# A change to a kernel

A Trainium2 kernel in raw Bass. Each change is traced through the code before it is run; then its result is given, and at the end why.

## The inputs

From the reference program:

~~~python
D_MODEL = 1024
BATCH = 1
SEQ = 256
DEPTH = 1
D_FF = 2816
PLE_DIM = 256
HG_HEADS = 4
HG_KDIM = 128
HG_VDIM = 128
HG_FDIM = HG_HEADS * HG_KDIM
HG_WIDTH = HG_HEADS * HG_VDIM
CHUNK = 64
MLA_HEADS = 4
Q_LORA = 256
KV_LORA = 128
NOPE_DIM = 128
ROPE_DIM = 64
V_DIM = 128
QK_DIM = NOPE_DIM + ROPE_DIM
MLA_WIDTH = MLA_HEADS * V_DIM
QBLOCK = 128
ROPE_THETA = 10000.0
MIX_WIDTH = HG_WIDTH + MLA_WIDTH
IN_SIZES = (HG_FDIM, HG_FDIM, HG_WIDTH, HG_WIDTH, Q_LORA, KV_LORA, ROPE_DIM)
IN_WIDTH = sum(IN_SIZES)
EPS = 1e-6
POOL_GROUPS = 4
POOL_WINDOWS = (2, 4, 8, 16)
POOL_GROUP_W = 128
POOL_W = POOL_GROUPS * POOL_GROUP_W
POOL_OUT_GROUP_W = D_MODEL // POOL_GROUPS
ATTN_HEADS = 16
HEAD_DIM = 64
ATTN_W = ATTN_HEADS * HEAD_DIM
Q_BLOCK = 128
N_BRANCH = 2
IN_W = POOL_W + 3 * ATTN_W + ATTN_HEADS + N_BRANCH * D_MODEL
PEER_HEADS = 8
N_KEYS = 128
N_EXPERTS = N_KEYS * N_KEYS
PEER_HALF = 128
PEER_KEY_DIM = 2 * PEER_HALF
PEER_TOPK = 16
TOK_CHUNK = 128
N_MOD = 6
def setup_inputs(seed=0):
    out = dict(first_inputs(seed))
    for name, value in second_inputs(seed + 1).items():
        if name != "x":
            out[name + "_2"] = value
    return out
def setup_inputs(seed=0):
    import zlib
    import numpy as np
    out = dict(_drawn_inputs(seed))
    spreads = {}
    factors = {'ln_ffn1': 4.16,
     'ln_mix': 2.889,
     'hg_out_norm': 4.942,
     'q_a_norm': 8.0,
     'kv_a_norm': 7.815,
     'ln_ffn2': 5.098,
     'ln_ple': 64.0,
     'norm1_g_2': 4.739,
     'pool_scale_2': 6.008,
     'norm2_g_2': 31.832,
     'final_g_2': 7.905}
    for name, (base, spread) in spreads.items():
        noise = np.random.default_rng([zlib.crc32(name.encode()), seed]).standard_normal(out[name].shape)
        drawn = base * np.exp(spread * noise) if base else spread * noise
        out[name] = __import__('jax').numpy.asarray(drawn.astype(out[name].dtype))
    for name, factor in factors.items():
        out[name] = (out[name] * factor).astype(out[name].dtype)
    return out
~~~

## The kernel

This version passes the check below. Parts that the changes do not touch are left out, as marked.

~~~python
from contextlib import ExitStack
import numpy as np
import concourse.bass as bass
from concourse import mybir
P = 128
T = 256
TB = T // P
D = 1024
C = D // P
FF = 2816
FC = FF // P
FB = FF // T
# ... lines 13 to 16 left out
AD = 64
PH = 8
NK = 128
TK = 16
EPS = 1e-6
# ... lines 22 to 24 left out
TILES = 4
BANKS = 4
# ... lines 27 to 52 left out
S_PLE = S_DOWN2 + C
S_IN2 = S_PLE + 4
N_IN2 = 22
S_OUT2 = S_IN2 + N_IN2
S_PQ = S_OUT2 + 4
S_END = S_PQ + PH
DOWN_SLOTS = C * FC // (2 * C)
def weight_slot(n):
    return n + (DOWN_SLOTS - C) * ((n >= S_IN) + (n >= S_PLE))
W_END = weight_slot(S_END)
def tiles_after(n):
    for first in (S_DOWN1, S_DOWN2):
        if first <= n < first + C:
            return 2 * weight_slot(first) + -(-FC * (n - first + 1) // C)
# ... lines 67 to 73 stand in the diff
    return tile % 2 == 0 and not busy
def low_part(tile):
    mine = on_vector(tile)
    return "low_dve" if mine else "low_pool", sum(on_vector(t) == mine for t in range(tile + 1))
# ... lines 78 to 114 left out
class Chain:
# ... lines 116 to 123 left out
    def apart(self):
        self.eng.sem_inc(self.waited, 1)
# ... lines 126 to 130 left out
def program(nc, a, out):
    with ExitStack() as ctx:
        sems = {}
        def S(name):
            if name not in sems:
                sems[name] = ctx.enter_context(nc.semaphore(name))
            return sems[name]
        def sb(name, shape, dt=F32):
            return ctx.enter_context(nc.sbuf_tensor(name, shape, dt))
        ps = ctx.enter_context(nc.psum_tensor("ps", [P, 8, 512], F32))
# ... lines 141 to 150 left out
        sq = sb("sq", [P, C, T])
        ones = sb("ones", [P, P])
        zeros = sb("zeros", [P, P])
        pT = sb("pT", [P, 2, T])
        eps = sb("eps", [P, 2])
        mod = sb("mod", [P, 6 * C])
        coef = sb("coef", [P, 4 * C])
# ... lines 158 to 163 left out
        std = sb("std", [P, 2, T])
# ... lines 165 to 188 left out
        def V(name, j=0, n=1):
            lo = VEC[name][0] + j
            return vec[:, lo:lo + n]
# ... lines 192 to 214 left out
        csq, osq, ostd = sq[:, 0:3, :], sq[:, 0:HH, :], sq[:, HH:C, :]
# ... lines 216 to 218 left out
        va = m["va"].rearrange("p (b n) -> p b n", b=TB)
        mixed = sq
        s = carve([("qp", AH * T), ("kp", AH * T), ("v", TB * D), ("ga", C * T), ("gb", C * T),
# ... lines 222 to 224 left out
        v2 = s["v"].rearrange("p (b n) -> p b n", b=TB)
        ga, gb = heads(s["ga"], C), heads(s["gb"], C)
# ... lines 227 to 233 left out
        e = carve([("qT", 4 * T), ("rows", 6 * 2 * D), ("h2", TB * D), ("junk", D), ("wk", 3 * 256), ("oh", 2 * 256),
                   ("vals", FEW * 64), ("sel", 32), ("few", FEW * 96)])
        qT = heads(e["qT"], 4)
        h2 = e["h2"].rearrange("p (b n) -> p b n", b=TB)
        gtrow, fgrow = small[:, PH * 512:PH * 512 + D], e["qT"]
        gtb = inv_count[:, :, :].rearrange("p g t -> p (g t)").rearrange("p (c t) -> p c t", c=C)
        rows_a = heads(e["rows"], 6)
        out_rows = h[:, :, :].rearrange("p c t -> p (c t)").rearrange("p (b n) -> p b n", b=TB)
# ... lines 242 to 247 stand in the diff
            hd = i % 4
            return pr[:, hd * P:(hd + 1) * P] if i < 4 else pr[:, 512 + hd * T:512 + (hd + 1) * T]
        def blocks(ap):
            return ap.rearrange("p (k n) -> p k n", k=C)
        def buffer(s):
            if s < 6:
                return rows_a[:, s, :]
            if s < 8:
                return ring[:, (weight_slot(S_PQ) + s - 6) % RAW, :]
# ... lines 257 to 283 left out
        def _(sp):
            def row(src, at):
                return src[at, :, :] if isinstance(at, int) else src[bass.ds(at, 1), :, :].rearrange("a p n -> p (a n)")
            def load(slot, turn=0):
                r, src = slot % RAW, row(a["w"], turn + slot)
                if slot >= RAW:
                    for t in range(2):
                        name, n = low_part(2 * (slot - RAW) + t)
                        sp.wait_ge(S(name), turn + n)
                        if not isinstance(turn, int):
                            sp.sem_inc(S("sp_waited"), 1)
# ... lines 295 to 341 left out
            sp.wait_ge(S("tiles_done"), tiles_after(S_OUT))
# ... lines 343 to 362 left out
            sp.dma_start(out[P:T, 512:D], out_rows[:, 1, 512:D]).then_inc(S("stored"), 16)
            sp.wait_ge(S("stored"), 16 * 3)
        @block.tensor
        def _(pe):
            mm = nc.tensor.matmul
            def bank(n, turn=0):
                if n >= BANKS:
                    pe.wait_ge(S("banks_freed"), turn + (n - BANKS + 1))
# ... lines 371 to 375 left out
            def features(n, turn=0, split_at=None, between=None, halves=(0, 1)):
                r = bank(n, turn)
                for t in halves:
# ... lines 379 to 381 left out
                    for k in range(C):
                        if split_at is not None and t == 0:
                            pe.wait_ge(S("high_x"), split_at * C + k + 1)
                        mm(to, hi[:, k, :], nh[:, k, :], start=(k == 0), stop=False)
                        mm(to, lo[:, k, :], nh[:, k, :], start=False, stop=False)
                    for k in range(C):
                        if split_at is not None and t == 0:
                            pe.wait_ge(S("low_x"), split_at * C + k + 1)
                        last = mm(to, hi[:, k, :], nl[:, k, :], start=False, stop=(k == C - 1))
                    last.then_inc(S("tiles_done"), 1)
                    if between and t == 0:
                        between()
            def tokens(n):
                r = bank(n)
                tile = 2 * weight_slot(n)
                split_tile(tile)
                split_tile(tile + 1)
                at = tile % TILES
                hi, lo = (w[:, at:at + 2, :].rearrange("p t (k n) -> p t k n", k=C) for w in (whi, wlo))
                for b in range(TB):
# ... lines 402 to 407 left out
                last.then_inc(S("tiles_done"), 2)
            def modulation(n, turn=0):
                pe.wait_ge(S("mod_summed"), turn + (n + MOD_RING))
                for j in range(2 * MOD_RING):
                    to = ps[:, 7, 2 * n + j:2 * n + j + 1] if isinstance(turn, int) else \
                        ps[:, 7, bass.ds(turn * 2 + (2 * n + j), 1)]
                    last = mm(to, mod_sum[:, j // 2, (j % 2) * P:(j % 2 + 1) * P], ones[:, 0:1], start=True, stop=True)
                last.then_inc(S("mod_read"), 1)
# ... lines 416 to 434 stand in the diff
                pe.wait_ge(S("root_inverted"), m + 1)
                for b in range(TB):
                    last = mm(ps[:, 4, T + b * P:T + (b + 1) * P], rinv[:, b:b + 1].to_broadcast([P, P]), ident,
                              start=True, stop=True, skip_group_check=True)
                last.then_inc(S("spread"), 1)
            def swiglu(n, mod, blocks_before, m, split_at):
                turns = FB // 2
                features(n, split_at=split_at)
                for j in range(1, 4):
                    features(n + j)
                with pe.Fori(1, turns) as i:
                    for j in range(4):
                        features(n + j, i * 4)
                        if j == 1:
                            modulation(mod - MOD_RING, i * 2)
# ... lines 450 to 452 left out
                for j in range(C):
                    r = bank(first + j)
                    to = ps[:, r, 0:T]
                    for k in range(FC):
# ... lines 457 to 459 left out
                        tile = 2 * weight_slot(first) + at // C
# ... lines 461 to 466 left out
                        if w == C - 1:
                            last.then_inc(S("tiles_done"), 1)
                    if j == 0:
                        modulation(mod + (turns - 1) * MOD_RING)
                    if j == 6:
                        modulation(mod + turns * MOD_RING)
                    if j >= 2:
                        square_sum(m, j - 2)
                square_sum(m, C - 2)
                square_sum(m, C - 1)
# ... lines 477 to 487 stand in the diff
                    last = mm(ps[:, 7, T + b * P:T + (b + 1) * P], rinv[:, TB + b:TB + b + 1].to_broadcast([P, P]), ident,
                              start=True, stop=True, skip_group_check=True)
                last.then_inc(S("plain_spread"), 1)
# ... lines 491 to 504 stand in the diff
                    bank(slot + 4)
                    for r in opened:
                        open_sums(r)
# ... lines 508 to 518 stand in the diff
                for hd in range(4):
                    score(hd, 0, ps[:, 5, hd * P:(hd + 1) * P])
                for hd in range(4):
                    last = score(hd, 1, ps[:, 6 + hd // 2, (hd % 2) * T:(hd % 2 + 1) * T])
                last.then_inc(S("scores_ready"), 1)
            def turn_probs(n, at):
# ... lines 525 to 530 left out
                for b in range(TB):
# ... lines 532 to 544 left out
            keep_busy(36, bank=5)
# ... lines 546 to 568 left out
            def latent_sums():
# ... lines 570 to 573 left out
                mm(to[:, 1, :], ones[:, :], csq[:, 2, :], start=True, stop=True).then_inc(S("latent_ready"), 1)
# ... lines 575 to 640 left out
            pe.wait_ge(S("banks_freed"), S_OUT)
# ... lines 642 to 655 left out
            pe.wait_ge(S("banks_freed"), S_OUT)
# ... lines 657 to 663 left out
            def hg_sums():
                pe.wait_ge(S("hg_squared"), 1)
                for j in range(2):
                    last = mm(ps[:, 2 + j, :], ones[:, :], osq[:, 2 * j:2 * j + 2, :], start=True, stop=True)
# ... lines 668 to 684 left out
            for c in range(4, C):
                ple_product(c, bank=(c - 4) // 2)
            keep_busy(12, bank=4)
            turn_probs(0, m)
            values(0, mla_value)
            pe.wait_ge(S("attended_read"), 1)
            pe.wait_ge(S("hg_gated"), 1)
# ... lines 692 to 698 stand in the diff
                for k in range(C):
                    last = mm(ps[0:96, 5, 0:T], wf[:, k, :], sq[:, k, :], start=(k == 0), stop=(k == C - 1))
                last.then_inc(S("forget_ready"), 1)
            for base, step in ((S_IN2, features), (S_IN2 + 4, features), (S_IN2 + 8, tokens)):
                for j in range(4):
                    if base == S_IN2 and j == 0:
                        step(base, split_at=5)
                    else:
                        step(base + j)
                    if base == S_IN2 and j == 1:
# ... lines 709 to 730 left out
            def fa_values(group):
                if group == 0:
                    pe.wait_ge(S("banks_freed"), S_IN2 + 12)
# ... lines 734 to 748 left out
            pe.wait_ge(S("banks_freed"), S_IN2 + 8)
# ... lines 750 to 830 left out
            def turn_around(src, n):
# ... lines 832 to 834 left out
                elif turned == 1:
                    pe.wait_ge(S("banks_freed"), S_PQ + 1)
# ... lines 837 to 844 left out
            def turn_residual():
                pe.wait_ge(S("banks_freed"), S_END)
# ... lines 847 to 864 left out
            for step, n in tensor_order():
# ... lines 866 to 869 left out
                if step == "query" and n == 1:
                    query(1, lambda: first_scores(1))
                    for part in range(2):
                        turn_around(sq, part)
# ... lines 874 to 876 left out
                if step == "query" and n >= 2:
                    query(n, lambda: key_scores(n - 1))
                    if n == 2:
                        for part in range(2, 4):
                            turn_around(sq, part)
# ... lines 882 to 889 left out
        def _(act):
# ... lines 891 to 894 left out
            act.dma_start(posi[:, :], a["pos"].partition_broadcast(ROPE).rearrange("p a t -> p (a t)")
                          ).then_inc(S("pos_landed"), 16)
            def square(m, c):
                if m == 0:
# ... lines 899 to 912 stand in the diff
                act.wait_ge(S("sum_ready"), m + 1)
                fn(std[:, 0, 0:TB], ps[:, 4, 0:T:P], ACT.Sqrt, bias=eps[:, 1:2] if m == 4 else eps[:, 0:1], scale=1.0 / D
                   ).then_inc(S("std_ready"), 1)
            def shift(k, first):
                for c in range(C if k == 0 else 0):
                    act.wait_ge(S("scaled"), c + 1)
                    fn(nh[:, c, :], sq[:, c, :], ACT.Identity, bias=mod[:, first + c:first + c + 1]
                       ).then_inc(S("high_x"), 1)
                if k == 0:
                    act.wait_ge(S("low_x"), 6 * C)
                for c in range(C):
                    act.wait_ge(S("scaled"), k * C + c + 1)
                    fn(sq[:, c, :], sq[:, c, :], ACT.Identity, bias=mod[:, first + c:first + c + 1]
                       ).then_inc(S("shifted"), 1)
            def high(tile, turn=0):
                slot = tile // 2
                if tile % 2 == 0:
                    act.wait_ge(S(f"landed{slot % RAW}"), turn * (16 // RAW) + 16 * (slot // RAW + 1))
                if tile >= TILES:
                    act.wait_ge(S("tiles_done"), turn * 2 + (tile - TILES + 1))
                at = (tile % 2) * TILE
                fn(whi[:, tile % TILES, :], ring[:, slot % RAW, at:at + TILE], ACT.Copy).then_inc(S("high_w"), 1)
            tile = 0
            def highs(n, turn=0):
                nonlocal tile
                while tile < min(n, 2 * weight_slot(S_PQ)):
                    high(tile, turn)
                    tile += 1
            def product(n, turn=0):
                highs(tiles_after(n) + TILES, turn)
                act.wait_ge(S("tiles_done"), turn * 2 + tiles_after(n))
            def high_x(c, x=sq):
# ... lines 945 to 950 left out
            fn(std[:, 1, 0:1], eps[:, 0:1], ACT.Sqrt)
# ... lines 952 to 961 left out
            def sines():
                act.wait_ge(S("angle"), 1)
                own(fn(sin[:, :], ang[:, 0, :], ACT.Sin))
                fn(cos[:, :], ang[:, 0, :], ACT.Sin, scale=0.5).then_inc(S("sines"), 1)
            def gate(n, b, before, turn=0):
                product(n, turn)
                if not (isinstance(b, int) and b + before == 0):
                    act.wait_ge(S("low_gu"), b + before)
                fn(silu[:, :, :], pair(n % BANKS), ACT.Silu).then_inc(S("silu_ready"), 1)
                product(n + 1, turn)
                act.wait_ge(S("banks_freed"), turn + n + 2)
                fn(gh[:, 2 * b:2 * b + 2, :] if isinstance(b, int) else gh[:, bass.ds(b * 2, 2), :],
                   silu[:, :, :], ACT.Copy).then_inc(S("high_gu"), 1)
            def swiglu(n, before):
                nonlocal tile
                turns = FB // 2
                gate(n, 0, before)
                gate(n + 2, 1, before)
                tile -= 8
                with act.Fori(1, turns) as i:
                    gate(n, i * 2, before, i * 4)
                    gate(n + 2, i * 2 + 1, before, i * 4)
                tile += 8 * (turns - 1)
                gate(n + 4 * turns, 2 * turns, before)
            swiglu(S_FFN1, 0)
            for c in range(C):
                square(1, c)
                if c == 4:
                    bounds_exp()
                if c == 5:
                    sines()
# ... lines 993 to 1000 stand in the diff
            act.wait_ge(S("banks_freed"), S_IN)
            for j in range(2):
                product(S_IN + j)
                fn(heads(m["b1"], HH)[:, 2 * j:2 * j + 2, :], pair((S_IN + j) % BANKS), ACT.Sigmoid)
                copied(S_IN + j, fn(hk[:, 2 * j:2 * j + 2, :], pair((S_IN + j) % BANKS), ACT.Sigmoid, scale=-1.0))
            for j in range(2):
                product(S_IN + 2 + j)
                copied(S_IN + 2 + j, fn(hq[:, 2 * j:2 * j + 2, :], pair((S_IN + 2 + j) % BANKS), ACT.Copy))
            product(S_IN + 4)
            copied(S_IN + 4, fn(cq[:, 0:2, :], pair((S_IN + 4) % BANKS), ACT.Copy))
            act.wait_ge(S("banks_freed"), S_IN + 5)
            fn(csq[:, 0:2, :], cq[:, 0:2, :], ACT.Square).then_inc(S("latent_squared"), 1)
            product(S_IN + 5)
            own(fn(cq[:, 2, :], pair((S_IN + 5) % BANKS)[:, 0, :], ACT.Copy))
            copied(S_IN + 5, fn(xr[0:ROPE, HH, :], pair((S_IN + 5) % BANKS)[0:ROPE, 1, :], ACT.Copy))
            fn(csq[:, 2, :], cq[:, 2, :], ACT.Square).then_inc(S("latent_squared"), 1)
            def values_out(j):
                product(S_IN + 6 + j)
                copied(S_IN + 6 + j, fn(hv[:, :, j * T:(j + 1) * T], pair((S_IN + 6 + j) % BANKS), ACT.Copy))
            def latent_out(n, to, rows=P):
                act.wait_ge(S("latent_ready"), n + 1)
                src = ps[0:rows, 6 + n % 2, :]
                fn(to, src if len(to.shape) == 2 else src.rearrange("p (t n) -> p t n", t=2), ACT.Copy
# ... lines 1024 to 1026 left out
            own(fn(std[:, 0, :], ps[:, 6, 0:T], ACT.Sqrt, bias=eps[:, 0:1], scale=1.0 / (2 * P)))
            fn(std[:, 1, :], ps[:, 6, T:2 * T], ACT.Sqrt, bias=eps[:, 0:1], scale=1.0 / P).then_inc(S("latent_copied"), 1)
# ... lines 1029 to 1042 left out
            def ple_out(j, bank):
                act.wait_ge(S("ple_ready"), j + 1)
                fn(ple[:, 2 * j:2 * j + 2, :], pair(bank), ACT.Copy).then_inc(S("ple_copied"), 1)
# ... lines 1046 to 1052 left out
            fn(ostd[:, :, :].rearrange("p h t -> p (h t)"), ps[:, 2:4, :].rearrange("p b n -> p (b n)"), ACT.Sqrt,
               bias=eps[:, 0:1], scale=1.0 / P).then_inc(S("hg_std"), 1)
            def exponentials(n, at):
                for i in range(8):
                    x = prob_columns(at["pr"], i)
                    act.wait_ge(S("logits"), 8 * n + i + 1)
                    ins = fn(x, x, ACT.Exp, scale=-1.0, bias=at["st"][:, i:i + 1], accum_out=at["st"][:, 8 + i:9 + i])
# ... lines 1060 to 1075 left out
            for c in range(C):
                square(2, c)
                if c == C - 3:
                    load_root()
# ... lines 1080 to 1082 left out
            for c in range(C):
                square(3, c)
                if c == C - 2:
                    load_root()
# ... lines 1087 to 1109 stand in the diff
            for dst, base in ((qp, S_IN2), (kp, S_IN2 + 4)):
                for j in range(4):
                    product(base + j)
                    src = pair((base + j) % BANKS)
                    fn(dst[0:AD, 4 * j:4 * j + 4:2, :], src[0:AD, :, :], ACT.Copy)
                    copied(base + j, fn(dst[AD:P, 4 * j + 1:4 * j + 4:2, :], src[AD:P, :, :], ACT.Copy))
                    if base == S_IN2 and j == 2:
                        act.wait_ge(S("decay_abs"), 1)
                        own(fn(fl[0:96, 1, :], fl[0:96, 1, :], ACT.Exp))
                        fn(fl[0:96, 1, :], fl[0:96, 1, :], ACT.Ln, bias=1.0).then_inc(S("decay_log"), 1)
            for j in range(4):
                product(S_IN2 + 8 + j)
                copied(S_IN2 + 8 + j, fn(v2[:, :, j * T:(j + 1) * T], pair((S_IN2 + 8 + j) % BANKS), ACT.Copy))
            def in2_out(j):
                slot = S_IN2 + 12 + j
                product(slot)
                if j < 2:
                    copied(slot, fn(up[:, 2 * j:2 * j + 2, 16:16 + T], pair(slot % BANKS), ACT.Copy))
                else:
                    to = gb if j < 6 else ga
                    c = (j - 2) % 4 * 2
                    copied(slot, fn(to[:, c:c + 2, :], pair(slot % BANKS), ACT.Sigmoid))
            first = 2 * weight_slot(S_IN2)
# ... lines 1133 to 1174 left out
            def first_out(b):
# ... lines 1176 to 1179 left out
                fn(scores[:, 0, b, :], ps[:, 6 + b, 0:T], ACT.Copy).then_inc(S(("first_copied", "banks_freed")[b]), 1)
# ... lines 1181 to 1186 left out
            def scores_out(hd):
                act.wait_ge(S("key_scores"), hd + 2)
                fn(scores[:, hd, :, :].rearrange("p b n -> p (b n)"), ps[:, (S_PQ + hd) % BANKS, :], ACT.Copy
                   ).then_inc(S("banks_freed"), 1)
            def activate(j, q, first, size):
# ... lines 1192 to 1195 left out
                act.wait_ge(S("weights"), j * GROUPS + q + 1)
                for k in range(first, first + size):
# ... lines 1198 to 1200 left out
                    fn(diagonal(g), ident, ACT.Copy, scale=u["w"][:, k:k + 1]).then_inc(S("diagonals"), 1)
# ... lines 1202 to 1214 left out
            act.wait_ge(S("banks_freed"), S_PQ)
# ... lines 1216 to 1262 left out
            fn(out_rows[:, 1, 0:512], e["junk"][:, 0:512], ACT.Copy, scale=lb[:, 7, 1:2]).then_inc(S("second_ready"), 1)
# ... lines 1264 to 1266 left out
        def _(dve):
# ... lines 1268 to 1273 left out
            def inverse_std(m):
                dve.wait_ge(S("std_ready"), m + 1)
                v.reciprocal(rinv[:, 0:TB], std[:, 0, 0:TB]).then_inc(S("root_inverted"), 1)
            def scaled(m, gain, to, sem):
# ... lines 1278 to 1281 left out
            def norm(m, gain, to, sem):
                inverse_std(m)
                scaled(m, gain, to, sem)
            tile = 0
            def lows(n, turn=0):
                nonlocal tile
                while tile < min(n, 2 * weight_slot(S_PQ)):
                    if on_vector(tile):
                        low(v, dve, tile, turn).then_inc(S("low_dve"), 1)
                    tile += 1
            def product(n, turn=0):
                lows(tiles_after(n) + TILES, turn)
                dve.wait_ge(S("tiles_done"), turn * 2 + tiles_after(n))
# ... lines 1295 to 1299 left out
            def low_shifted(at, first):
                for c in range(C):
                    dve.wait_ge(S("high_x"), at * C + c + 1)
                    v.scalar_tensor_tensor(nl[:, c, :], sq[:, c, :], mod[:, first + c:first + c + 1],
                                           nh[:, c, :].bitcast(F32), ALU.add, ALU.subtract).then_inc(S("low_x"), 1)
# ... lines 1305 to 1336 left out
            def gated(n, b, before, turn=0):
                product(n + 1, turn)
                dve.wait_ge(S("silu_ready"), b + (before + 1))
                v.tensor_tensor(silu[:, :, :], silu[:, :, :], pair((n + 1) % BANKS), ALU.mult
                                ).then_inc(S("banks_freed"), 2)
                dve.wait_ge(S("high_gu"), b + (before + 1))
# ... lines 1343 to 1345 left out
            def weighted(j, pairs, turn=0, part=None):
# ... lines 1347 to 1355 left out
                if part in (None, 1):
                    dve.sem_inc(S("mod_summed"), 1)
            def swiglu(n, before, mod):
                nonlocal tile
                turns, pairs = FB // 2, mod // 2
                for b in range(2):
                    gated(n + 2 * b, b, before)
                    weighted(mod + b, pairs)
                tile -= 8
                with dve.Fori(1, turns) as i:
                    own.loop(i - 1, 2 * C)
                    for b in range(2):
                        gated(n + 2 * b, i * 2 + b, before, i * 4)
                        weighted(mod + b, i + pairs, i * 2)
                own.end(turns - 1)
                tile += 8 * (turns - 1)
                gated(n + 4 * turns, 2 * turns, before)
            def modulated(first):
                dve.wait_ge(S("mod_read"), (first + MODS // 2) // MOD_RING)
                own(v.tensor_tensor(mod[:, 2 * first:2 * first + MODS], ps[:, 7, 2 * first:2 * first + MODS],
                                    V("b_mod", 2 * first, MODS), ALU.add))
            swiglu(S_FFN1, 0, 0)
            def half_residual(slot, mod):
                turns = FB // 2
                for j in range(C):
                    product(slot + j)
                    v.scalar_tensor_tensor(h[:, j, :], ps[:, (slot + j) % BANKS, 0:T], 0.5, h[:, j, :], ALU.mult,
                                           ALU.add).then_inc(S("banks_freed"), 1)
                    if j < 4:
                        weighted(mod + 2 * turns + j // 2, turns + mod // 2, part=j % 2)
                    if mod == 0 and j in (4, 5):
                        angles(j - 4)
# ... lines 1388 to 1395 stand in the diff
            f = heads(m["b0"], HH)
            raw = heads(m["b1"], HH)
            for hd in range(HH):
                if hd % 2 == 0:
                    dve.wait_ge(S("banks_freed"), S_IN + hd // 2 + 1)
                one_less, least = lb[:, 1, hd:hd + 1], lb[:, 0, hd:hd + 1]
                v.tensor_scalar(f[:, hd, :], raw[:, hd, :], one_less, least, ALU.mult, ALU.add)
                own(v.tensor_scalar(hk[:, hd, :], hk[:, hd, :], one_less, None, ALU.mult))
            dve.wait_ge(S("banks_freed"), S_IN + 4)
# ... lines 1405 to 1413 left out
            def widen(n):
# ... lines 1415 to 1423 left out
                dve.sem_inc(S("level_operands"), 1)
# ... lines 1425 to 1436 left out
            for n in range(2, LEVELS + 1):
# ... lines 1438 to 1442 left out
                if n >= 5:
# ... lines 1444 to 1449 left out
                    dve.sem_inc(S("rotated"), 1)
            dve.wait_ge(S("level_ready"), LEVELS + 2)
            v.tensor_copy(m["sc7"], ps[:, 4, :]).then_inc(S("scores_built"), 1)
            v.tensor_tensor(rot[0:ROPE, :, :], rot[0:ROPE, :, :], rt[0:ROPE, :, :], ALU.add).then_inc(S("rope_done"), 1)
# ... lines 1454 to 1465 left out
            def inverses(n, at):
                st = at["st"]
                for b in range(TB):
                    dve.wait_ge(S("probs_exp"), TB * n + b + 1)
# ... lines 1470 to 1478 left out
            for hd in range(HH):
                ins = v.scalar_tensor_tensor(ho[:, hd, :], ho[:, hd, :], V("hg_norm", hd), osq[:, hd, :], ALU.mult, ALU.mult)
# ... lines 1481 to 1485 left out
            dve.wait_ge(S("banks_freed"), S_OUT)
            low_x(2)
            for j in range(4):
                product(S_OUT + j)
                v.tensor_tensor(h[:, 2 * j:2 * j + 2, :], pair((S_OUT + j) % BANKS), h[:, 2 * j:2 * j + 2, :], ALU.add
                                ).then_inc(S("banks_freed"), 1)
            norm(2, V("ffn2", 0, C), sq, "normed")
            low_x(3)
            swiglu(S_FFN2, FB, MODS // 2)
            half_residual(S_DOWN2, MODS // 2)
# ... lines 1496 to 1517 stand in the diff
            dve.wait_ge(S("plain_spread"), 1)
            for c in range(C):
                ins = v.scalar_tensor_tensor(h[:, c, :], h[:, c, :], V("final1", c), ps[:, 7, T:2 * T], ALU.mult, ALU.mult)
            own(ins)
            first = 2 * weight_slot(S_IN2)
            lows(first + 7)
            dve.wait_ge(S("forget_ready"), 1)
            own(v.tensor_scalar(fl[0:96, 0, :], ps[0:96, 5, 0:T], vec[0:96, slice(*VEC["b_f"])], None, ALU.add))
            own(v.tensor_scalar(fl[0:96, 2, :], fl[0:96, 0, :], -1.0, None, ALU.mult))
            v.tensor_tensor(fl[0:96, 1, :], fl[0:96, 0, :], fl[0:96, 2, :], ALU.min).then_inc(S("decay_abs"), 1)
            lows(first + 9)
# ... lines 1529 to 1531 left out
            lows(first + 10)
            dve.wait_ge(S("decay_log"), 1)
            own(v.tensor_tensor(fl[0:96, 0, :], fl[0:96, 2, :], fl[0:96, 1, :], ALU.subtract))
            own(v.tensor_tensor_scan(fl[0:96, 4, :], fl[0:96, 3, :], fl[0:96, 0, :], 0.0, ALU.mult, ALU.add))
# ... lines 1536 to 1538 left out
            lows(first + 11)
            dve.wait_ge(S("padded"), 1)
            for row, odd in ((AD, 0), (0, 1)):
                rs = slice(row, row + 32)
                for dst, src, sel in ((qp, 0, "sel_q"), (kp, 1, "sel_k")):
                    v.tensor_tensor(dst[rs, odd:AH:2, :], over(fl[rs, src, :], AH // 2),
                                    cols(con[rs, CON[sel][0] + odd:CON[sel][1]:2], T), ALU.add
                                    ).then_inc(S("decay_rows"), 1)
                    lows(first + 13 + 4 * odd + 2 * src)
            def attended(group):
                dve.wait_ge(S("attended"), group + 2)
                dve.wait_ge(S("banks_freed"), S_IN2 + 15 + group)
                two = slice(2 * group, 2 * group + 2)
                v.tensor_tensor(gb[:, two, :], gb[:, two, :], pair(4), ALU.mult).then_inc(S("attended_read"), 1)
            def pool_gated(g):
                dve.wait_ge(S("pool_ready"), g + 1)
                dve.wait_ge(S("banks_freed"), S_IN2 + 19 + g)
# ... lines 1556 to 1560 left out
            def branch(g):
# ... lines 1562 to 1564 left out
                v.tensor_tensor(gb[:, two, :], gb[:, two, :], ga[:, two, :], ALU.add).then_inc(S("branches"), 1)
            scale = float(AD) ** -0.5
# ... lines 1567 to 1575 left out
            lows(first + 38)
            logits(3, s, scale)
            attended(1)
            inverses(3, s)
            lows(first + 43)
            logits(4, s, scale)
            attended(2)
            inverses(4, s)
            lows(first + 44)
            pool_gated(0)
            lows(first + 45)
            pool_gated(1)
            branch(0)
            lows(first + 46)
            pool_gated(2)
            branch(1)
            lows(first + 47)
# ... lines 1593 to 1597 left out
            for j in range(4):
                product(S_OUT2 + j)
                for t in range(2):
                    c = 2 * j + t
# ... lines 1602 to 1608 stand in the diff
            work, index = e["wk"], e["sel"].bitcast(U32)
            cand = work[:, 0:256]
            def top16(values, to_values, to_index, spare, apart=False):
                own(v.max(to_values[:, 0:8], values), apart)
# ... lines 1613 to 1616 left out
            def choose_keys(j, p):
# ... lines 1618 to 1620 left out
                else:
                    dve.wait_ge(S("banks_freed"), S_PQ + head + 1)
                top16(scores[:, head, b, p * NK:(p + 1) * NK], unit(j)["vals"][:, p * 16:(p + 1) * 16],
                      index[:, p * 16:(p + 1) * 16], work[:, 256:256 + NK])
            def pair_sums(j, apart=False):
                u = unit(j)
                own(v.tensor_copy(work[:, 512:544], index))
                own(v.tensor_tensor(cand.rearrange("p (i j) -> p i j", i=TK), cols(u["vals"][:, 0:TK], TK),
                                    over(u["vals"][:, TK:2 * TK], TK), ALU.add), apart)
# ... lines 1630 to 1634 left out
            def half_experts(lo):
# ... lines 1636 to 1643 left out
                shape = [P, 2, TK // 2, TK]
# ... lines 1645 to 1649 left out
                v.scalar_tensor_tensor(unit(0)["index"][:, at], value[:, 0, :], float(NK), value[:, 1, :],
                                       ALU.mult, ALU.add).then_inc(S("first_indices"), 1)
            def choose_first():
# ... lines 1653 to 1663 left out
                dve.sem_inc(S("indices"), 1)
# ... lines 1665 to 1674 left out
            def choose_experts(j):
                expert_lists()
                v.scalar_tensor_tensor(unit(j)["index"], work[:, 576:592], float(NK), work[:, 592:608],
                                       ALU.mult, ALU.add).then_inc(S("indices"), 1)
# ... lines 1679 to 1695 left out
            def weigh(j, q, first, size):
# ... lines 1697 to 1701 left out
                v.scalar_tensor_tensor(u["w"][:, at], u["act"][:, at], u["inv"], u["expo"][:, at], ALU.mult, ALU.mult
                                       ).then_inc(S("weights"), 1)
            def weigh_turn(j, q):
# ... lines 1705 to 1709 left out
                v.scalar_tensor_tensor(u["w"][:, at], u["act"][:, at], u["inv"], turn_of_ring(j, q * GROUP, GROUP),
                                       ALU.mult, ALU.mult).then_inc(S("weights"), 1)
            def choose_turn(j, part):
# ... lines 1713 to 1724 left out
                else:
                    expert_lists()
                    dve.wait_ge(S("weighed"), (j + (AHEAD - FEW + 1)) * TK)
                    v.scalar_tensor_tensor(turn_of_ring(j + AHEAD, 80, 16).bitcast(U32), work[:, 576:592], float(NK),
                                           work[:, 592:608], ALU.mult, ALU.add).then_inc(S("indices"), 1)
# ... lines 1730 to 1737 left out
            def total(b):
                for x in range(2):
# ... lines 1740 to 1746 left out
                    dve.sem_inc(S("summed"), 1)
# ... lines 1748 to 1757 left out
            def scaled_last():
                own(v.tensor_tensor(e["junk"][:, 0:512], out_rows[:, 1, 0:512], fgrow[:, 0:512], ALU.mult))
                dve.sem_inc(S("gained"), 1)
                inverse(1)
                dve.sem_inc(S("inverted"), 1)
# ... lines 1763 to 1785 left out
            dve.wait_ge(S("banks_freed"), S_PQ + PH)
# ... lines 1787 to 1801 left out
        def _(pool):
# ... lines 1803 to 1807 left out
            g.memset(ones[:, :], 1.0).then_inc(S("constants"), 2)
# ... lines 1809 to 1820 left out
            pool.wait_ge(S("tiles_done"), tiles_after(S_IN - 1))
# ... lines 1822 to 1825 left out
            pool.wait_ge(S("tiles_done"), tiles_after(S_PLE - 1))
# ... lines 1827 to 1834 left out
            pool.sem_inc(S("padded"), 1)
            split(S_IN2 + 2, S_IN2 + 16)
            pool.wait_ge(S("small_landed"), 16 * 6)
            pool.wait_ge(S("banks_freed"), S_IN2 + 14)
# ... lines 1839 to 1916 left out
        both = [blocks(w[0]).reshape(FB, 2 * C, P, P) for w in (gate, up)]
# ... lines 1918 to 1964 left out
~~~

## The check

Each version is built for the chip and then run in the instruction-level simulator with its race detector on. The run must end, and the outputs must be finite and agree with the reference within bounds. A version can fail by a data race, a semaphore race, a deadlock, NaN or inf, wrong values, a read of memory that it has not written, or a refusal by the build. The simulator fills memory that was never written with NaN and refuses most reads of bytes that still belong to an earlier tile. The race detector takes semaphore waits and drains, with what follows from them, as order. Queue order serves between TensorE's matmuls and transposes, except in the row-tile case below; on another engine it does not order a compute instruction's write after an earlier compute instruction's read, whatever the distance. It also counts as data races, when nothing orders them, two engines on one PSUM bank and 32-partition quadrant, reads included; two matmuls from different row tiles of one tiling mode into one bank and quadrant; and two Pool instructions in which different Q7 cores both read or both write the same 16 partitions, the cores being counted from each operand's start partition. A wait on an engine's compute instruction covers its earlier compute instructions. Most reads of SBUF or PSUM bytes last written under another tensor's name are refused, padding included.

## Change 1, to the kernel above

~~~diff
--- before.py
+++ after.py
@@ -67,7 +67,7 @@
     return 2 * weight_slot(n) + 2
 def on_vector(tile):
     n = tile // 2
-    if weight_slot(S_IN2 + 2) <= n < weight_slot(S_OUT2 + 2):
+    if weight_slot(S_PLE + 2) <= n < weight_slot(S_OUT2 + 2):
         return True
     busy = any(weight_slot(lo) <= n < weight_slot(hi) for lo, hi in ((S_IN + 2, S_OUT + 2), (S_OUT2 + 2, S_PQ)))
     busy = busy or n in (weight_slot(S_DOWN1) + 2, weight_slot(S_DOWN2) + 2)
@@ -242,6 +242,7 @@
         scores = small[:, 0:PH * 512].rearrange("p (h b n) -> p h b n", h=PH, b=TB)
         squares = scores[:, 0:4, 0, :]
         ple = keys[:, :, :].rearrange("p a b -> p (a b)").rearrange("p (c t) -> p c t", c=C)
+        both_gains = coef[:, 2 * C:4 * C].rearrange("p (c x) -> p c x", x=2)
         def pair(r):
             return ps[:, r, :].rearrange("p (t n) -> p t n", t=2)
         def prob_columns(pr, i):
@@ -416,19 +417,22 @@
             def keep_busy(n, bank):
                 for _ in range(n):
                     mm(ps[:, bank, 3 * P:4 * P], ones[:, :], ones[:, :], start=True, stop=True, skip_group_check=True)
-            def sums_of_tokens(bank, x, c):
+            def sums_of_tokens(bank, x, c, weights=None):
                 if c == 0:
                     mm(ps[:, bank, 0:T], zeros[:, :], ones[:, :].unsqueeze(1).to_broadcast([P, TB, P]), start=True,
                        stop=False, skip_group_check=True)
+                by = ones[:, :] if weights is None else weights[:, c, :]
                 for b in range(TB):
-                    last = mm(ps[:, bank, b * P:(b + 1) * P], x[:, c, b * P:(b + 1) * P], ones[:, :], start=False,
+                    last = mm(ps[:, bank, b * P:b * P + by.shape[1]], x[:, c, b * P:(b + 1) * P], by, start=False,
                               stop=(c == C - 1), skip_group_check=True)
                 return last
             def square_sum(m, c):
                 pe.wait_ge(S("squared"), m * C + c + 1)
                 if c == 0 and m:
                     pe.wait_ge(S("std_ready"), m)
-                last = sums_of_tokens(4, sq, c)
+                if c == 0 and m == 4:
+                    pe.wait_ge(S("gain_squared"), 1)
+                last = sums_of_tokens(4, sq, c, both_gains if m == 4 else None)
                 if c == C - 1:
                     last.then_inc(S("sum_ready"), 1)
             def spread(m):
@@ -477,11 +481,6 @@
                 keep_busy(3, bank=6)
                 spread(m)
                 keep_busy(3, bank=6)
-            def plain_sum(c):
-                pe.wait_ge(S("plain_squared"), c + 1)
-                last = sums_of_tokens(7, ga, c)
-                if c == C - 1:
-                    last.then_inc(S("plain_summed"), 1)
             def plain_spread():
                 pe.wait_ge(S("plain_inverted"), 1)
                 for b in range(TB):
@@ -491,14 +490,12 @@
             def open_sums(bank):
                 mm(ps[:, bank, 0:T], zeros[:, :], ones[:, :].unsqueeze(1).to_broadcast([P, TB, P]), start=True,
                    stop=False, skip_group_check=True)
-            def residual(slot, split_at, m, plain=False, opened=()):
+            def residual(slot, split_at, m, opened=()):
                 for j in range(4):
                     features(slot + j, split_at=None if j else split_at)
                     if j >= 1:
                         for c in (2 * j - 2, 2 * j - 1):
                             square_sum(m, c)
-                            if plain:
-                                plain_sum(c)
                 square_sum(m, C - 2)
                 square_sum(m, C - 1)
                 if opened:
@@ -508,11 +505,7 @@
                 else:
                     keep_busy(3, bank=(slot + 2) % BANKS)
                 spread(m)
-                if plain:
-                    plain_sum(C - 2)
-                    plain_sum(C - 1)
-                else:
-                    keep_busy(3, bank=(slot + 2) % BANKS)
+                keep_busy(3, bank=(slot + 2) % BANKS)
             def attention(n, score):
                 if n >= 1:
                     pe.wait_ge(S("probsT_copied"), n)
@@ -692,7 +685,7 @@
             pe.wait_ge(S("ple_copied"), 4)
             residual(S_OUT, 2, 2)
             swiglu(S_FFN2, MODS // 2, FB, 3, 3)
-            residual(S_PLE, 4, 4, plain=True)
+            residual(S_PLE, 4, 4)
             def forget():
                 pe.wait_ge(S("shifted"), C)
                 pe.wait_ge(S("ple_added"), 4)
@@ -899,14 +892,12 @@
                     act.wait_ge(S(f"x_landed{c // (C // 2)}"), 16)
                 else:
                     n = {1: S_DOWN1, 2: S_OUT, 3: S_DOWN2, 4: S_PLE, 5: S_OUT2}[m] + (c if m in (1, 3) else c // 2)
-                    product(n)
+                    if m != 4:
+                        product(n)
                     act.wait_ge(S("banks_freed"), n + 1)
                 if m:
                     act.wait_ge(S("sum_ready"), m)
-                scale = coef[:, 3 * C + c:3 * C + c + 1] if m == 4 else 1.0
-                fn(sq[:, c, :], h[:, c, :], ACT.Square, scale=scale).then_inc(S("squared"), 1)
-            def plain_square(c):
-                fn(ga[:, c, :], h[:, c, :], ACT.Square).then_inc(S("plain_squared"), 1)
+                fn(sq[:, c, :], h[:, c, :], ACT.Square).then_inc(S("squared"), 1)
             def load_root():
                 fn(std[:, 1, 4:5], eps[:, 0:1], ACT.Sqrt)
             def root(m):
@@ -993,8 +984,6 @@
                 if c == C - 2:
                     load_root()
             root(1)
-            act.wait_ge(S("gain_squared"), 1)
-            own(fn(coef[:, 3 * C:4 * C], coef[:, 2 * C:3 * C], ACT.Sqrt, bias=eps[:, 0:1]))
             high_norm(1)
             def copied(slot, *ins):
                 ins[-1].then_inc(S("banks_freed"), 1)
@@ -1087,23 +1076,18 @@
             root(3)
             high_norm(3)
             for j in range(4):
-                product(S_PLE + j)
-                if j:
-                    act.wait_ge(S("banks_freed"), S_PLE + j)
+                before = tiles_after(S_PLE + j)
+                highs(before + TILES - 1)
+                act.wait_ge(S("tiles_done"), before)
                 fn(silu[:, :, :], pair((S_PLE + j) % BANKS), ACT.Sigmoid).then_inc(S("ple_gate"), 1)
-                if j:
-                    for c in (2 * j - 2, 2 * j - 1):
-                        square(4, c)
-                    for c in (2 * j - 2, 2 * j - 1):
-                        plain_square(c)
-            load_root()
-            square(4, C - 2)
-            square(4, C - 1)
+                if j < 3:
+                    highs(before + TILES)
+                else:
+                    load_root()
+                square(4, 2 * j)
+                square(4, 2 * j + 1)
             root(4)
-            plain_square(C - 2)
-            plain_square(C - 1)
-            act.wait_ge(S("plain_summed"), 1)
-            fn(std[:, 1, 0:TB], ps[:, 7, 0:T:P], ACT.Sqrt, bias=eps[:, 0:1], scale=1.0 / D).then_inc(S("plain_std"), 1)
+            fn(std[:, 1, 0:TB], ps[:, 4, 1:T:P], ACT.Sqrt, bias=eps[:, 0:1], scale=1.0 / D).then_inc(S("plain_std"), 1)
             shift(0, 0)
             act.wait_ge(S("padded"), 1)
             act.wait_ge(S("banks_freed"), S_IN2)
@@ -1388,8 +1372,6 @@
                     if mod == 0 and j == 6:
                         bounds()
             half_residual(S_DOWN1, 0)
-            own(v.tensor_tensor(coef[:, 2 * C:3 * C], V("final1", 0, C), V("final1", 0, C), ALU.mult))
-            dve.sem_inc(S("gain_squared"), 1)
             norm(1, V("mix", 0, C), sq, "normed")
             low_x(1)
             modulated(0)
@@ -1496,22 +1478,30 @@
             norm(3, V("ple", 0, C), sq, "normed")
             low_x(4)
             modulated(MODS // 2)
+            def modulated_gain(gain, scale_at, also=None):
+                co = coef[:, 0:C]
+                own(v.tensor_scalar(coef[:, C:2 * C], mod[:, scale_at:scale_at + C], 1.0, None, ALU.add))
+                own(v.tensor_tensor(co, coef[:, C:2 * C], gain, ALU.mult))
+                if also is not None:
+                    own(v.tensor_tensor(co, co, also, ALU.mult))
+            v.memset(both_gains[:, :, 1], 1.0)
+            own(v.tensor_tensor(both_gains[:, :, 0], V("final1", 0, C), V("final1", 0, C), ALU.mult))
+            own(v.tensor_scalar(both_gains[:, :, 0], both_gains[:, :, 0], EPS, None, ALU.add))
+            dve.sem_inc(S("gain_squared"), 1)
+            modulated_gain(V("norm1", 0, C), C, V("final1", 0, C))
             for j in range(4):
-                product(S_PLE + j)
+                before = tiles_after(S_PLE + j)
+                lows(before + TILES - 1)
+                dve.wait_ge(S("tiles_done"), before)
                 dve.wait_ge(S("ple_gate"), j + 1)
                 dve.wait_ge(S("ple_copied"), j + 1)
                 own(v.tensor_tensor(silu[:, :, :], silu[:, :, :], ple[:, 2 * j:2 * j + 2, :], ALU.mult))
                 v.tensor_tensor(h[:, 2 * j:2 * j + 2, :], silu[:, :, :], h[:, 2 * j:2 * j + 2, :], ALU.add
                                 ).then_inc(S("banks_freed"), 1)
                 dve.sem_inc(S("ple_added"), 1)
-            def modulated_norm(m, gain, scale_at, also=None):
-                co = coef[:, 0:C]
-                own(v.tensor_scalar(coef[:, C:2 * C], mod[:, scale_at:scale_at + C], 1.0, None, ALU.add))
-                own(v.tensor_tensor(co, coef[:, C:2 * C], gain, ALU.mult))
-                if also is not None:
-                    own(v.tensor_tensor(co, co, also, ALU.mult))
-                norm(m, co, sq, "scaled")
-            modulated_norm(4, V("norm1", 0, C), C, V("final1", 0, C))
+                if j < 3:
+                    lows(before + TILES)
+            norm(4, coef[:, 0:C], sq, "scaled")
             low_shifted(5, 0)
             dve.wait_ge(S("plain_std"), 1)
             v.reciprocal(rinv[:, TB:2 * TB], std[:, 1, 0:TB]).then_inc(S("plain_inverted"), 1)
@@ -1602,7 +1592,8 @@
                     ins = v.scalar_tensor_tensor(h[:, c, :], pair((S_OUT2 + j) % BANKS)[:, t, :],
                                                  mod[:, 2 * C + c:2 * C + c + 1], h[:, c, :], ALU.mult, ALU.add)
                 ins.then_inc(S("banks_freed"), 1)
-            modulated_norm(5, V("norm2", 0, C), 4 * C)
+            modulated_gain(V("norm2", 0, C), 4 * C)
+            norm(5, coef[:, 0:C], sq, "scaled")
             v.tensor_tensor(gtb, cols(mod[:, 5 * C:6 * C], P),
                             ones[:, :].unsqueeze(1).to_broadcast([P, C, P]), ALU.mult).then_inc(S("gate_columns"), 1)
             iota = K("iota")
~~~

### Trace

1. The hunks in order.
 - `on_vector`: the all-vector range now starts at `weight_slot(S_PLE + 2)`, moving tiles from Pool to DVE; `low_dve`/`low_pool` counts follow.
 - `both_gains`: a view of `coef[:, 2C:4C]` as [P, 8, 2].
 - `sums_of_tokens`: gains `weights`; the output is 2 columns per token block at m == 4.
 - `square_sum`: waits `gain_squared` at m == 4.
 - `plain_sum` and its bank 7 sums go; `residual` loses `plain`.
 - ACT `square`: no `product` at m == 4 and no scale; `plain_square` goes; the `coef` Sqrt goes.
 - ACT S_PLE loop: reordered; plain std now reads `ps[:, 4, 1:T:P]`.
 - DVE: the `gain_squared` block moves after `modulated(MODS // 2)`; `modulated_gain` runs before the loop; `norm` follows it.
 - After S_OUT2: `modulated_gain` then `norm(5, ...)`.

2. `on_vector` and the split. Tiles of S_PLE+2, S_PLE+3 and S_IN2, S_IN2+1 become DVE tiles. Pool's printed calls include `split(S_IN2 + 2, S_IN2 + 16)`, and `split` itself is left out. Does Pool need to know? `low_part` derives both names and counts from `on_vector`, so SP and `split_tile` can follow. Pool's earlier split calls are in left-out lines; if they skip tiles for which `on_vector` is true, nothing changes hands twice. The old range already lay wholly inside `split(S_IN2 + 2, ...)`, so that call had nothing but DVE tiles to skip, which shows `split` tests `on_vector`.

3. DVE tile order. `lows` visits all tiles monotonically, processing those on vector. In the S_PLE loop, `before = tiles_after(S_PLE + j)` = 2·weight_slot + 2. `lows(before + TILES - 1)` covers tiles up to before+2. PE needs tiles below `before` for this product, and these were lowed. The fourth tile, index before+3, uses the slot of tile before−1, so its low would wait for `tiles_done` ≥ before. The ACT `high(tile)` says exactly that: `tiles_done >= tile - TILES + 1` = before for tile before+3. Holding it back until after the add is deadlock-safe: PE gets `before+3` tiles and the wait needs only `before`.

4. For j < 3 `lows(before + TILES)` follows the add. For j = 3 it does not; the next tile is lowed by a later `lows(first + 7)`, with first = 2·weight_slot(S_IN2). If S_PLE+3 is followed by S_IN2 (S_IN2 = S_PLE + 4), before at j = 3 equals first; `lows(first + 3)` has been done and first+3 is left. Does anything wait on tile first+3 before `lows(first + 7)`? PE's features(S_IN2) needs tiles first and first+1. features(S_IN2+1) needs first+2 and first+3. DVE's `lows(first + 7)` comes after `plain_spread` (wait `plain_spread` 1), and `low_shifted(5, 0)` precedes it.

5. Does `plain_spread` on PE precede features(S_IN2+1)? The printed hook is `if base == S_IN2 and j == 1:` with a left-out body, after step(S_IN2+1). Does DVE's `plain_spread` wait then depend on features(S_IN2+1), which depends on tile first+3, lowed only after that wait? In the old code `product(S_PLE + 3)` called `lows(before + TILES)` = first+4, and tile first+3 belonged to Pool or DVE. The old code thus had PE able to run S_IN2+1 without DVE. The new one hinges on where `plain_spread()` and `forget()` are called. The printed line `dve.wait_ge(S("forget_ready"), 1)` follows `lows(first + 7)`, and that lies after the `plain_spread` wait.

6. Possible places for `plain_spread()`: the left-out lines 709-730 (body of j == 1, or later), or inside features' `between`. The printed call `step(base, split_at=5)` for j = 0 has no `between`. The lines after `residual(S_PLE, 4, 4)` are printed from `def forget():` to the loop: `forget`'s definition (its first two waits, then the sums and `forget_ready`), then `for base, step`. No call of `plain_spread()` is printed between `residual` and the loop; the diff hunk shows `residual(S_PLE, 4, 4)`, `def forget():`, two waits, and the next printed lines continue with `for k in range(C)`. One line of the numbering between hunk and print needs checking.

7. The hunk begins at old line 692 and covers 7 lines, 692-698: `pe.wait_ge(S("ple_copied"), 4)`, `residual(S_OUT, 2, 2)`, `swiglu`, `residual(S_PLE...)`, `def forget():`, two waits. Printed continuation 699-701 is the forget sums, 702 the `for base` loop, 703 `for j`, 704-707 the step, 708 `if base == S_IN2 and j == 1:`, then left-out 709. So `plain_spread()` is called at 709 or later, unless `residual` or `spread` calls it. `residual` is fully printed across hunks except lines 501-503 and 505-507, which are the `if opened` lines and `open_sums`; `spread`'s end is printed in part. Neither is specific to m == 4. So `plain_spread()` comes after features(S_IN2 + 1).

8. The chain by hand. features(S_IN2+1) runs tiles first+2 and first+3, where the left-out lines 379-381 wait for the tile's split. Tile first+3: `on_vector` has n = weight_slot(S_IN2)+1, inside the new range, so it is DVE's. DVE: loop j = 3 stops at tile first+2; then `norm(4)`, `low_shifted(5, 0)`, `wait plain_std`, reciprocal, `wait plain_spread 1`. `plain_spread` is set by PE after features(S_IN2+1), which waits for `low_dve` of tile first+3, issued at `lows(first + 7)` after the wait. The DVE hunk prints lines up to the reciprocal and 1517; next printed line 1518 is the `plain_spread` wait. Is anything between?

9. The hunk is 22 old lines from 1496 to 1517, and its last line is the reciprocal; 1518 is the wait. Nothing sits between. `low_shifted` is printed and has no `lows`; are `norm`'s parts free of it? `inverse_std` is printed without; `scaled` has left-out lines 1278-1281, four lines, holding waits and the scalar loop, with no tile count argument.

10. Before the change tile first+3 had n = weight_slot(S_IN2)+1, outside the old range; the last line `tile % 2 == 0 and not busy` gave odd tiles to Pool, so first+3, odd as first is even, was Pool's. That explains why the passing code did not stall. The change makes it DVE's and also drops the lowering at j = 3.

11. Could tile first+3 have been lowed earlier? `lows(before + TILES - 1)` at j = 3: before = 2·weight_slot(S_PLE+3)+2. `weight_slot` adds the same offset for n ≥ S_PLE, so before = 2·weight_slot(S_IN2) = first. `lows(first + 3)` runs while tile < first+3: last tile first+2. Confirmed. ACT's own fourth tile comes through later `highs(first + ...)` in product(S_IN2), whose `tiles_done` wait is reached by features(S_IN2), so ACT does not matter.

12. Remaining places. The weighted sums: token-block columns b·P and b·P+1, root reads `0:T:P`, plain `1:T:P`; gain² + EPS matches the old sqrt bias. `gain_squared` precedes `squared` use. The `memset` of `both_gains[:, :, 1]` is covered by a later `own` on DVE. Bank 4 is next written by spread at T onward, apart from columns 1 and P+1, though std reads bank 4 while spread may write it: spread waits `root_inverted`, reached after root(4) only, so ACT's plain read of bank 4 may overlap PE's `ps[:, 4, T + ...]` writes on one bank.

13. That overlap is on the same bank and all quadrants. `root(4)` sets `std_ready`, DVE inverts, PE spreads into bank 4, while the plain Sqrt follows on ACT with no wait that orders it against spread. The Trainium skill's PSUM page says that a TensorE write and a ScalarE read on one bank and quadrant collide at any address. The spread's wait for `root_inverted` covers only root's Sqrt, the instruction before the plain one. `std_ready` m+1 is incremented by root's fn, not the later one. So the collision has no ordering line, whether or not it happens in time.

14. Ranking. The unordered bank 4 pair occurs at S_PLE's end, before S_IN2+1. A detector that works from waits flags it on every schedule and earlier than the stall of steps 7 to 11. Against this, `keep_busy` and spread timing cannot supply order, and the printed wait list has none. The race is forecast first; the deadlock is the close second.

Verdict before the run: it fails with a data race (chance of passing: 4 in 100).

### Result

The version failed with a data race.

~~~text
PsumBankConflict: PSUM bank conflict (core 0): PE WRITE(ps) and the earlier Activation READ(ps) both use PSUM bank 4, partitions 0-31, and nothing orders them: the earlier instruction is Activation instruction #357 and engine PE is only synchronized with Activation instructions through #356.
Prior Instruction I-7165 : ACT Activation out=[dt.float32@std_set+256:[[512, 128], [1, 2]]] in=[dt.float32@ps_set+2049:[[4096, 128], [128, 2]], dt.float32@eps_set:[[2, 128], [1, 1]], 0.0009765625, 0] func=ActivationFunctionType.Sqrt  update:S[plain_std]++1
Current Instruction I-4197 :  PE Matmult wait:S[root_inverted]>=5 out=[dt.float32@ps_set+2304:[[4096, 128], [1, 128]]] in=[dt.float32@con_set:[[499, 128], [1, 128]], dt.float32@rinv_set:[[4, 128], [0, 128]]] start_tensor_calc=True stop_tensor_calc=True tile_size=(128, 128) tile_position=(0, 0) 
~~~

## Trying a fix

Steps 12 and 13 found this: Activation #357 is the plain `Sqrt` that updates `plain_std`, and PE, ordered only through #356, writes bank 4 after `root_inverted>=5`. `spread(4)` must also wait for `plain_std`. The stall of steps 8 to 11 likely hides behind it; tile `first+3` needs lowering before the `plain_spread` wait.

~~~diff
--- before.py
+++ after.py
@@ -438,4 +438,6 @@
             def spread(m):
                 pe.wait_ge(S("root_inverted"), m + 1)
+                if m == 4:
+                    pe.wait_ge(S("plain_std"), 1)
                 for b in range(TB):
                     last = mm(ps[:, 4, T + b * P:T + (b + 1) * P], rinv[:, b:b + 1].to_broadcast([P, P]), ident,
@@ -1506,4 +1508,5 @@
             dve.wait_ge(S("plain_std"), 1)
             v.reciprocal(rinv[:, TB:2 * TB], std[:, 1, 0:TB]).then_inc(S("plain_inverted"), 1)
+            lows(2 * weight_slot(S_IN2) + 4)
             dve.wait_ge(S("plain_spread"), 1)
             for c in range(C):
~~~

The added wait names the increment of the bank 4 reader itself, and ACT reaches that `Sqrt` without needing the spread. The early `lows` call comes after `low_shifted(5, 0)`, so ACT can leave `shift(0, 0)` and supply the high part of tile `first+3`, while `tiles_done` has already reached `first`. What remains at risk is the left-out body of `split` on Pool, and any left-out order that ties `padded` to later DVE work. Both look unlikely. Chance of passing: 82 in 100.

The patched version passed the check.

The run confirms the patch as a whole; it was not run on a chip. The `plain_std` wait cures the race with the order that was missing, and gives up the overlap of `spread(4)` with the plain Sqrt. No run tested the `lows` hunk alone, and the stall it is meant to prevent was never shown: that part rests on left-out lines, such as where `plain_spread()` is called. No printed line shows a further place to mend.

## Why change 1 failed

Before the change the plain sums lived in bank 7, and `plain_spread` waited for `plain_inverted`, which follows `plain_std`. On a chip the page states that overlapping accesses raise `PSUM_COLLISION` and corrupt reads; whether these two overlap in time was not run.

The trace in hindsight. Step 13 decided it, and step 12 set it up.

Two side remarks are false, and neither carries the verdict. Step 2 reverses a containment: the old range runs from `S_IN2 + 2` to `S_OUT2 + 2`, which is `S_IN2 + 24`, so `split(S_IN2 + 2, S_IN2 + 16)` lies inside it and not the other way round. That `split` tests `on_vector` was inferred from an unprinted body. Step 7 calls lines 501-503 and 505-507 of `residual` unprinted and `spread` printed in part; with the hunks both functions are printed in full, and 501-503 are the inner `plain_sum` call and the last two `square_sum` calls.

The stall of steps 7 to 11 was never seen: the race ended the first run, and the patched version lowers tile first+3 before the `plain_spread` wait. The suspicion leans on left-out lines: where `plain_spread()` is called, the split waits inside `features`, and four lines of `scaled`. The pass agrees with it without proving a hang.

To carry over. When a statistic is moved into a PSUM bank that another engine writes soon after, check that the writer's waits, with what follows from them, cover every earlier read of that bank and quadrant by another engine, the last one included. A wait that counts only an earlier read on the same engine is not enough, and disjoint columns do not help.
